# A change to a kernel

A Trainium2 kernel in Tile for eight cores. Each change is traced through the code before it is run; then its result is given, and at the end why.

## The inputs

From the reference program:

~~~python
D_MODEL = 2048
BATCH = 1
SEQ = 512
DEPTH = 1
CHUNK = 64
HEAD_DIM = 128
N_HEADS_SB = 8
N_HEADS_FOX = 8
W_SB = N_HEADS_SB * HEAD_DIM
W_FOX = N_HEADS_FOX * HEAD_DIM
MIX_WIDTH = W_SB + W_FOX
IN_COLS = 3 * W_SB + 3 * W_FOX + N_HEADS_FOX
D_FF = 4 * D_MODEL
Q_BLOCK = 128
EPS = 1e-6
kernel_name = "hybrid_stickbreaking_fox_block"
_drawn_inputs = setup_float32
def setup_float32(seed: int = 0) -> dict:
    key = jax.random.key(0)
    ks = jax.random.split(key, 12)
    f32 = jnp.float32
    x = jax.random.normal(ks[0], (BATCH, SEQ, D_MODEL), f32)
    g_attn = 1.0 + 0.05 * jax.random.normal(ks[1], (DEPTH, D_MODEL), f32)
    w_in = jax.random.normal(ks[2], (DEPTH, D_MODEL, IN_COLS), f32) * D_MODEL ** -0.5
    b_f = jax.random.uniform(ks[3], (DEPTH, N_HEADS_FOX), f32, 1.0, 4.0)
    g_out_sb = 1.0 + 0.05 * jax.random.normal(ks[4], (DEPTH, W_SB), f32)
    g_out_fox = 1.0 + 0.05 * jax.random.normal(ks[5], (DEPTH, W_FOX), f32)
    w_out = jax.random.normal(ks[6], (DEPTH, MIX_WIDTH, D_MODEL), f32) * MIX_WIDTH ** -0.5
    g_mlp = 1.0 + 0.05 * jax.random.normal(ks[7], (DEPTH, D_MODEL), f32)
    w_up = jax.random.normal(ks[8], (DEPTH, D_MODEL, D_FF), f32) * D_MODEL ** -0.5
    w_down = jax.random.normal(ks[9], (DEPTH, D_FF, D_MODEL), f32) * D_FF ** -0.5
    g_final = 1.0 + 0.05 * jax.random.normal(ks[10], (D_MODEL,), f32)
    return {"x": x, "g_attn": g_attn, "w_in": w_in, "b_f": b_f,
            "g_out_sb": g_out_sb, "g_out_fox": g_out_fox, "w_out": w_out,
            "g_mlp": g_mlp, "w_up": w_up, "w_down": w_down, "g_final": g_final}
def setup_float32(seed=0):
    import zlib
    import numpy as np
    out = dict(_drawn_inputs(seed))
    spreads = {}
    factors = {}
    for name, (base, spread) in spreads.items():
        noise = np.random.default_rng([zlib.crc32(name.encode()), seed]).standard_normal(out[name].shape)
        drawn = base * np.exp(spread * noise) if base else spread * noise
        out[name] = __import__('jax').numpy.asarray(drawn.astype(out[name].dtype))
    for name, factor in factors.items():
        out[name] = (out[name] * factor).astype(out[name].dtype)
    return out
def setup_inputs():
    return {k: jnp.asarray(v).astype(jnp.bfloat16) for k, v in setup_float32(0).items()}
~~~

## The kernel

This version passes the check below.

~~~python
import numpy as np
from concourse import mybir, bass
BF = mybir.dt.bfloat16
F32 = mybir.dt.float32
ACT = mybir.ActivationFunctionType
OP = mybir.AluOpType
AX = mybir.AxisListType
EPS = 1e-6
SCALE = 128 ** -0.5
BIG = -1.0e30
def input_shard_spec():
    a = ("core_a", "core_b", "hbm")
    return {"w_up": (None, None, a), "w_down": (None, a, None)}
def kernel(tc, ins, outs):
    nc = tc.nc
    x, w_in, w_out = ins["x"], ins["w_in"], ins["w_out"]
    w_up, w_down = ins["w_up"], ins["w_down"]
    out = outs[0]
    G8 = [list(range(8))]
    sp_pid = nc.sync.partition_id()
    tab = np.zeros((128, 32), np.float32)
    for p in range(128):
        tab[p, p % 16] = 1.0
        tab[p, 16 + p // 8] = 1.0
    tab_d = nc.inline_tensor(tab)
    from contextlib import ExitStack
    es = ExitStack()
    with es:
        cp = es.enter_context(tc.sbuf_pool(name="cp", bufs=1))
        wp = es.enter_context(tc.sbuf_pool(name="wp", bufs=1))
        rp = es.enter_context(tc.sbuf_pool(name="rp", bufs=1))
        sp = es.enter_context(tc.sbuf_pool(name="sp", bufs=2))
        pp = es.enter_context(tc.psum_pool(name="pp", bufs=1))
        def ps(shape, dt=F32):
            return pp.tile(shape, dt, tag="mm", name="mm", bufs=3)
        def pz(shape, dt=F32):
            return pp.tile(shape, dt, tag="pz", name="pz", bufs=3)
        def pt_(shape, dt=F32):
            return pp.tile(shape, dt, tag="pt", name="pt", bufs=2)
        nc.scalar.preload_act_table_set("natural_log_exp_and_others")
        es.enter_context(tc.manual_schedule(engines={mybir.EngineType.PE}))
        early = tc.sbuf_pool(name="early", bufs=1)
        ep = early.__enter__()
        xt = []
        for i in range(4):
            xt.append(ep.tile([128, 2048], BF, name=f"x{i}"))
        def load_x(i):
            nc.sync.dma_start(out=xt[i][:], in_=x[0, i * 128:(i + 1) * 128, :])
        def load_w(dst, col, n=128):
            nc.sync.dma_start(
                out=dst,
                in_=w_in[0, :, bass.ds(sp_pid * n + col, n)].rearrange("(k p) c -> p k c", p=128))
        wq_s = ep.tile([128, 16, 128], BF, name="wq_s")
        wk_s = ep.tile([128, 16, 128], BF, name="wk_s")
        wq_f = ep.tile([128, 16, 128], BF, name="wq_f")
        wk_f = ep.tile([128, 16, 128], BF, name="wk_f")
        wv = ep.tile([128, 16, 257], BF, name="wv")
        load_x(0)
        grow = cp.tile([34, 128], BF, name="grow")
        nc.sync.dma_start(out=grow[0:16, :], in_=ins["g_attn"][0].rearrange("(k p) -> k p", p=128))
        load_x(1)
        load_w(wq_s[:], 0)
        load_x(2)
        load_x(3)
        load_w(wk_s[:], 1024)
        load_w(wv[:, :, 0:128], 2048)
        load_w(wv[:, :, 128:256], 5120)
        load_w(wv[:, :, 256:257], 6144, 1)
        load_w(wq_f[:], 3072)
        load_w(wk_f[:], 4096)
        nc.sync.dma_start(out=grow[16:32, :], in_=ins["g_mlp"][0].rearrange("(k p) -> k p", p=128))
        nc.sync.dma_start(out=grow[32:33, :], in_=ins["g_out_sb"][0:1, bass.ds(sp_pid * 128, 128)])
        nc.sync.dma_start(out=grow[33:34, :], in_=ins["g_out_fox"][0:1, bass.ds(sp_pid * 128, 128)])
        bfr = cp.tile([128, 1], BF, name="bfr")
        nc.sync.dma_start(out=bfr[:], in_=ins["b_f"][0, bass.ds(sp_pid, 1)].partition_broadcast(128))
        tabs = cp.tile([128, 32], F32, name="tabs")
        nc.sync.dma_start(out=tabs[:], in_=tab_d[:])
        wo = wp.tile([128, 2, 2048], BF, name="wo")
        nc.sync.dma_start(out=wo[:, 0, :], in_=w_out[0, bass.ds(sp_pid * 128, 128), :])
        nc.sync.dma_start(out=wo[:, 1, :], in_=w_out[0, bass.ds(sp_pid * 128 + 1024, 128), :])
        xres = []
        for b in range(4):
            t = cp.tile([128, 256], BF, name=f"xres{b}")
            nc.sync.dma_start(out=t[:], in_=x[0, bass.ds(sp_pid * 16 + b * 128, 16), :]
                              .rearrange("t (c d) -> (t c) d", c=8))
            xres.append(t)
        gfin = cp.tile([128, 256], BF, name="gfin")
        nc.sync.dma_start(out=gfin[:], in_=ins["g_final"][:].rearrange("(c d) -> c d", c=8)
                          .unsqueeze(0).to_broadcast([16, 8, 256]))
        wu = []
        for c in range(4):
            t = wp.tile([128, 16, 256], BF, name=f"wu{c}")
            nc.sync.dma_start(out=t[:], in_=w_up[0, :, c * 256:(c + 1) * 256].rearrange("(k p) c -> p k c", p=128))
            wu.append(t)
        g = nc.gpsimd
        ones = cp.tile([128, 512], BF, name="ones")
        g.memset(ones[:], 1.0)
        ident = cp.tile([128, 128], BF, name="ident")
        g.affine_select(out=ident[:], in_=ones[:, 0:128], pattern=[[-1, 128]], compare_op=OP.is_equal,
                        fill=0.0, base=0, channel_multiplier=1)
        epsb = cp.tile([128, 1], F32, name="epsb")
        g.memset(epsb[:], EPS)
        zer = cp.tile([128, 512], BF, name="zer")
        g.memset(zer[:], 0.0)
        nones = cp.tile([128, 512], BF, name="nones")
        g.memset(nones[:], -1.0)
        negm = cp.tile([128, 2, 256], BF, name="negm")
        g.affine_select(out=negm[:], in_=zer[:].rearrange("p (a b) -> p a b", a=2), pattern=[[-128, 2], [1, 256]],
                        compare_op=OP.is_gt, fill=BIG, base=0, channel_multiplier=-1)
        ntri = cp.tile([128, 128], BF, name="ntri")
        g.affine_select(out=ntri[:], in_=nones[:, 0:128], pattern=[[-1, 128]], compare_op=OP.is_ge,
                        fill=0.0, base=0, channel_multiplier=1)
        ntx = cp.tile([128, 512], BF, name="ntx")
        g.affine_select(out=ntx[:], in_=nones[:], pattern=[[1, 512]], compare_op=OP.is_ge,
                        fill=0.0, base=0, channel_multiplier=-1)
        mq = cp.tile([128, 128], BF, name="mq")
        g.affine_select(out=mq[:], in_=zer[:, 0:128], pattern=[[-1, 128]], compare_op=OP.is_ge,
                        fill=BIG, base=0, channel_multiplier=1)
        sel = cp.tile([128, 8, 16, 8], BF, name="sel")
        g.memset(sel[:], 0.0)
        for c in range(8):
            g.tensor_copy(sel[:, c, :, c], tabs[:, 0:16])
        gsum = cp.tile([128, 16, 8], F32, name="gsum")
        g.tensor_copy(gsum[:], tabs[:, 16:32].unsqueeze(2).to_broadcast([128, 16, 8]))
        bf32 = cp.tile([128, 1], F32, name="bf32")
        g.tensor_copy(bf32[:], bfr[:])
        gT = cp.tile([128, 16], F32, name="gT")
        gp = pt_([128, 64], BF)
        nc.tensor.transpose(gp[:, 0:16], grow[0:16, :], ident[0:16, 0:16])
        nc.vector.tensor_copy(gT[:], gp[:, 0:16])
        hT = [ep.tile([128, 16, 256], BF, name=f"hT{h}") for h in range(2)]
        def rstd_of(ss, n):
            lnv = sp.tile([128, 1], F32, tag="lnv", name="lnv", bufs=4)
            nc.scalar.activation(lnv[:], ss, ACT.Ln, bias=epsb[:], scale=1.0 / n)
            r = sp.tile([128, 1], F32, tag="rstd", name="rstd", bufs=4)
            nc.scalar.activation(r[:], lnv[:], ACT.Exp, scale=-0.5)
            return r
        def norm_block(i):
            junk = sp.tile([128, 2048], BF, tag="junk", name="junk", bufs=1)
            ss = sp.tile([128, 1], F32, tag="ss", name="ss", bufs=4)
            if i % 2 == 0:
                nc.scalar.activation(junk[:], xt[i][:], ACT.Square, accum_out=ss[:])
            else:
                nc.vector.scalar_tensor_tensor(out=junk[:], in0=xt[i][:], scalar=1.0, in1=xt[i][:],
                                               op0=OP.mult, op1=OP.mult, accum_out=ss[:])
            r = rstd_of(ss[:], 2048.0)
            nc.vector.tensor_scalar(out=xt[i][:], in0=xt[i][:], scalar1=r[:], scalar2=None, op0=OP.mult)
            h, b = i // 2, i % 2
            for kq in range(2):
                tp = ps([128, 8, 128], BF)
                for k in range(8):
                    kk = kq * 8 + k
                    nc.tensor.transpose(tp[:, k, :], xt[i][:, kk * 128:(kk + 1) * 128], ident[:])
                nc.vector.tensor_tensor(
                    out=hT[h][:, kq * 8:(kq + 1) * 8, b * 128:(b + 1) * 128], in0=tp[:],
                    in1=gT[:, kq * 8:(kq + 1) * 8].unsqueeze(2).to_broadcast([128, 8, 128]), op=OP.mult)
        gT2 = cp.tile([128, 18], F32, name="gT2")
        def gains2():
            gp2 = pt_([128, 64], BF)
            nc.tensor.transpose(gp2[:, 0:34], grow[:, :], ident[0:34, 0:34])
            nc.vector.tensor_copy(gT2[:], gp2[:, 16:34])
        qs = cp.tile([128, 512], BF, name="qs")
        ks = cp.tile([128, 512], BF, name="ks")
        qf = cp.tile([128, 512], BF, name="qf")
        kf = cp.tile([128, 512], BF, name="kf")
        vs = [cp.tile([128, 128], BF, name=f"vs{i}") for i in range(4)]
        vf = [cp.tile([128, 128], BF, name=f"vf{i}") for i in range(4)]
        fl = [cp.tile([128, 2], F32, name=f"fl{h}") for h in range(2)]
        def qkv_t(dst, w, h, scale, eng):
            p = ps([128, 256])
            for k in range(16):
                nc.tensor.matmul(p[:], lhsT=w[:, k, :], rhs=hT[h][:, k, :], start=(k == 0), stop=(k == 15))
            d = dst[:, h * 256:(h + 1) * 256]
            if eng == "a":
                nc.scalar.activation(d, p[:], ACT.Copy, scale=scale)
            else:
                nc.vector.tensor_scalar(out=d, in0=p[:], scalar1=scale, scalar2=None, op0=OP.mult)
        def qkv_v(i):
            h, b = i // 2, i % 2
            p = ps([128, 257])
            for k in range(16):
                nc.tensor.matmul(p[:], lhsT=hT[h][:, k, b * 128:(b + 1) * 128], rhs=wv[:, k, :],
                                 start=(k == 0), stop=(k == 15))
            nc.vector.tensor_copy(vs[i][:], p[:, 0:128])
            nc.scalar.activation(vf[i][:], p[:, 128:256], ACT.Copy)
            nc.vector.tensor_scalar(out=fl[h][:, b:b + 1], in0=p[:, 256:257], scalar1=bf32[:], scalar2=None, op0=OP.add)
        lfb = {}
        def gates(h):
            ab = sp.tile([128, 2], F32, tag="g_ab", name="g_ab")
            nc.scalar.activation(ab[:], fl[h][:], ACT.Abs)
            e = sp.tile([128, 2], F32, tag="g_e", name="g_e")
            nc.scalar.activation(e[:], ab[:], ACT.Exp, scale=-1.0)
            l = sp.tile([128, 2], F32, tag="g_l", name="g_l")
            nc.scalar.activation(l[:], e[:], ACT.Ln, bias=1.0)
            lf = sp.tile([128, 2], F32, tag="g_lf", name="g_lf")
            nc.vector.scalar_tensor_tensor(out=lf[:], in0=fl[h][:], scalar=0.0, in1=l[:], op0=OP.min, op1=OP.subtract)
            hib = sp.tile([128, 2], BF, tag="g_hi", name="g_hi")
            nc.vector.tensor_copy(hib[:], lf[:])
            lo = sp.tile([128, 2], F32, tag="g_lo", name="g_lo")
            nc.vector.tensor_tensor(out=lo[:], in0=lf[:], in1=hib[:], op=OP.subtract)
            for b in range(2):
                i = 2 * h + b
                th = cp.tile([128, 128], BF, name=f"lfh{i}")
                tl = cp.tile([128, 128], BF, name=f"lfl{i}")
                nc.vector.tensor_scalar(out=th[:], in0=ones[:, 0:128], scalar1=lf[:, b:b + 1], scalar2=None, op0=OP.mult)
                nc.vector.tensor_scalar(out=tl[:], in0=ones[:, 0:128], scalar1=lo[:, b:b + 1], scalar2=None, op0=OP.mult)
                lfb[i] = (th, tl)
        mixT = [cp.tile([128, 2, 128], BF, name=f"mixT{i}") for i in range(4)]
        def head_out(i, head, o, rs):
            junk = sp.tile([128, 128], BF, tag="hj", name="hj")
            ss = sp.tile([128, 1], F32, tag="hss", name="hss", bufs=4)
            if rs is None:
                nc.scalar.activation(junk[:], o[:], ACT.Square, accum_out=ss[:])
            else:
                nc.scalar.activation(junk[:], o[:], ACT.Square, scale=rs[:], accum_out=ss[:])
            r = rstd_of(ss[:], 128.0)
            on = sp.tile([128, 128], BF, tag="on", name="on", bufs=4)
            if rs is None:
                nc.vector.tensor_scalar(out=on[:], in0=o[:], scalar1=r[:], scalar2=None, op0=OP.mult)
            else:
                nc.vector.tensor_scalar(out=on[:], in0=o[:], scalar1=r[:], scalar2=rs[:], op0=OP.mult, op1=OP.mult)
            yield
            tp = pt_([128, 128], BF)
            nc.tensor.transpose(tp[:], on[:], ident[:])
            nc.vector.tensor_scalar(out=mixT[i][:, head, :], in0=tp[:], scalar1=gT2[:, 16 + head:17 + head],
                                    scalar2=None, op0=OP.mult)
        def sb(h):
            n2 = h + 1
            q = qs[:, h * 256:(h + 1) * 256]
            zp, hi, lo = [], [], []
            for jp in range(n2):
                z = pz([128, 2, 256])
                nc.tensor.matmul(z[:], lhsT=ident[:],
                                 rhs=(negm[:] if jp == h else zer[:].rearrange("p (a b) -> p a b", a=2)),
                                 start=True, stop=True)
                for jj in range(2):
                    j = 2 * jp + jj
                    nc.tensor.matmul(z[:, jj, :], lhsT=ks[:, j * 128:(j + 1) * 128], rhs=q, start=False, stop=True,
                                     skip_group_check=True)
                zp.append(z)
            for jp in reversed(range(n2)):
                z = zp[jp]
                ab = sp.tile([128, 2, 256], F32, tag="ab", name="ab")
                nc.scalar.activation(ab[:], z[:], ACT.Abs)
                nc.scalar.activation(ab[:], ab[:], ACT.Exp, scale=-1.0)
                nc.scalar.activation(ab[:], ab[:], ACT.Ln, bias=1.0)
                s = sp.tile([128, 2, 256], F32, tag="spl", name="spl")
                nc.vector.scalar_tensor_tensor(out=s[:], in0=z[:], scalar=0.0, in1=ab[:], op0=OP.max, op1=OP.add)
                th = sp.tile([128, 2, 256], BF, tag="sphi", name="sphi", bufs=3)
                nc.vector.tensor_copy(th[:], s[:])
                tl = sp.tile([128, 2, 256], BF, tag="splo", name="splo", bufs=3)
                nc.vector.tensor_tensor(out=tl[:], in0=s[:], in1=th[:], op=OP.subtract)
                hi.insert(0, th)
                lo.insert(0, tl)
            yield
            aT = [None] * n2
            for jp in reversed(range(n2)):
                z = zp[jp]
                for jj in range(2):
                    j = 2 * jp + jj
                    seq = [(jq, t) for jq in range(j, 2 * n2) for t in (hi, lo)]
                    for n, (jq, t) in enumerate(seq):
                        nc.tensor.matmul(z[:, jj, :], lhsT=(ntri[:] if jq == j else nones[:, 0:128]),
                                         rhs=t[jq // 2][:, jq % 2, :], start=False, stop=True,
                                         skip_group_check=True)
                a = sp.tile([128, 2, 256], BF, tag="aT", name="aT", bufs=3)
                nc.scalar.activation(a[:], z[:], ACT.Exp)
                aT[jp] = a
            yield
            gens = []
            for b in range(2):
                i = 2 * h + b
                o = pt_([128, 128])
                for j in range(i + 1):
                    nc.tensor.matmul(o[:], lhsT=aT[j // 2][:, j % 2, b * 128:(b + 1) * 128], rhs=vs[j][:],
                                     start=(j == 0), stop=(j == i))
                gn = head_out(i, 0, o, None)
                next(gn)
                gens.append(gn)
            yield
            for gn in gens:
                fin_gen(gn)
        def fox(i):
            nk = (i + 1) * 128
            z = pz([128, 512])
            nc.tensor.matmul(z[:, 0:nk], lhsT=qf[:, i * 128:(i + 1) * 128], rhs=kf[:, 0:nk], start=True, stop=True)
            for j in range(i + 1):
                for t in range(2):
                    nc.tensor.matmul(z[:, j * 128:nk], lhsT=lfb[j][t][:], rhs=ntx[:, 0:nk - j * 128],
                                     start=False, stop=True, skip_group_check=True)
            nc.tensor.matmul(z[:, i * 128:nk], lhsT=ident[:], rhs=mq[:], start=False, stop=True, skip_group_check=True)
            nm = sp.tile([128, 1], F32, tag="nm", name="nm")
            nc.vector.tensor_reduce(out=nm[:], in_=z[:, 0:nk], axis=AX.X, op=OP.max, negate=True)
            p = sp.tile([128, 512], BF, tag="pf", name="pf")
            s = sp.tile([128, 1], F32, tag="psm", name="psm")
            nc.scalar.activation(p[:, 0:nk], z[:, 0:nk], ACT.Exp, bias=nm[:], accum_out=s[:])
            rs = sp.tile([128, 1], F32, tag="prs", name="prs")
            nc.vector.reciprocal(rs[:], s[:])
            yield
            tp = pt_([128, 4, 128], BF)
            for j in range(i + 1):
                nc.tensor.transpose(tp[:, j, :], p[:, j * 128:(j + 1) * 128], ident[:])
            pT = sp.tile([128, 4, 128], BF, tag="pT", name="pT")
            nc.vector.tensor_copy(pT[:, 0:i + 1, :], tp[:, 0:i + 1, :])
            yield
            o = pt_([128, 128])
            for j in range(i + 1):
                nc.tensor.matmul(o[:], lhsT=pT[:, j, :], rhs=vf[j][:], start=(j == 0), stop=(j == i))
            gn = head_out(i, 1, o, rs)
            next(gn)
            yield
            fin_gen(gn)
        def fin_gen(gn):
            for _ in gn:
                pass
        rcv = [rp.tile([128, 2048], BF, name=f"rcv{b}") for b in range(4)]
        hh = [rp.tile([128, 2, 8, 16, 16], BF, name=f"hh{h}") for h in range(2)]
        x1 = [cp.tile([128, 256], F32, name=f"x1_{b}") for b in range(4)]
        r2 = [cp.tile([128, 1], F32, name=f"r2_{b}") for b in range(4)]
        def a2a(cc, sem, dst, src):
            inc = cc.remote_dma_broadcast_einops(dst[:], src[:], remote_sem=sem, rearrange="R (S t) f -> S (R t) f")
            cc.wait_inc(sem, inc, acquire=[dst[:]])
        def evac4(pt, banks):
            for c in range(4):
                if c % 2 == 0:
                    nc.scalar.activation(pt[:, c * 512:(c + 1) * 512], banks[c][:], ACT.Copy)
                else:
                    nc.vector.tensor_copy(pt[:, c * 512:(c + 1) * 512], banks[c][:])
        def outproj(cc, i):
            banks = []
            for c in range(4):
                p = ps([128, 512])
                for hd in range(2):
                    nc.tensor.matmul(p[:], lhsT=mixT[i][:, hd, :], rhs=wo[:, hd, c * 512:(c + 1) * 512],
                                     start=(hd == 0), stop=(hd == 1))
                banks.append(p)
            pt = sp.tile([128, 2048], BF, tag="part", name="part", bufs=2)
            evac4(pt, banks)
            a2a(cc, cc.sems[i], rcv[i], pt)
        def sum8(rc):
            y = pz([128, 256])
            for c in range(8):
                nc.tensor.matmul(y[:], lhsT=sel[:, c, :, :], rhs=rc[:, c * 256:(c + 1) * 256], start=(c == 0), stop=(c == 7))
            return y
        def gsq(src):
            junk = sp.tile([128, 256], BF, tag="j2", name="j2")
            ss = sp.tile([128, 1], F32, tag="ss2", name="ss2")
            nc.scalar.activation(junk[:], src, ACT.Square, accum_out=ss[:])
            gs = pt_([128, 1])
            nc.tensor.matmul(gs[:], lhsT=gsum[:].rearrange("p a b -> p (a b)"), rhs=ss[:], start=True, stop=True)
            return gs
        def mid(cc, i):
            h, b = i // 2, i % 2
            y = sum8(rcv[i])
            nc.vector.tensor_tensor(out=x1[i][:], in0=y[:], in1=xres[i][:], op=OP.add)
            xb = sp.tile([128, 256], BF, tag="xb", name="xb")
            nc.scalar.activation(xb[:], x1[i][:], ACT.Copy)
            tp = pt_([128, 2, 128], BF)
            for hf in range(2):
                nc.tensor.transpose(tp[:, hf, :], xb[:, hf * 128:(hf + 1) * 128], ident[:])
            xs = sp.tile([128, 16, 16], BF, tag="xs", name="xs")
            nc.vector.tensor_tensor(
                out=xs[:].rearrange("p (c a) t -> p a t c", a=2),
                in0=tp[:].rearrange("p a (t c) -> p a t c", c=8),
                in1=gT2[:, 0:16].rearrange("p (c a) -> p a c", a=2).unsqueeze(2).to_broadcast([128, 2, 16, 8]),
                op=OP.mult)
            inc = cc.remote_dma_broadcast_einops(hh[h][:, b].rearrange("p r k t -> p r (k t)"),
                                                 xs[:].rearrange("p k t -> p (k t)"),
                                                 remote_sem=cc.sems[4 + i], repeat="R p f -> S p R f")
            cc.wait_inc(cc.sems[4 + i], inc, acquire=[hh[h][:, b].rearrange("p r k t -> p r (k t)")])
            gs = gsq(x1[i][:])
            v = sp.tile([128, 1], F32, tag="v2", name="v2")
            nc.vector.tensor_scalar(out=v[:], in0=gs[:], scalar1=1.0 / 2048, scalar2=EPS, op0=OP.mult, op1=OP.add)
            nc.vector.reciprocal(r2[i][:], v[:])
        def up(h):
            u = []
            for f in range(8):
                p = ps([128, 256])
                for k in range(16):
                    nc.tensor.matmul(p[:], lhsT=wu[f // 2][:, k, (f % 2) * 128:(f % 2 + 1) * 128],
                                     rhs=hh[h][:, :, :, k, :], start=(k == 0), stop=(k == 15))
                r = sp.tile([128, 256], BF, tag="ur", name="ur", bufs=3)
                nc.scalar.activation(r[:], p[:], ACT.Relu)
                t = sp.tile([128, 256], BF, tag="u", name="u", bufs=12)
                nc.vector.tensor_tensor(out=t[:], in0=r[:], in1=r[:], op=OP.mult)
                u.append(t)
            return u
        def down(cc, i, u, rcv2):
            b = i % 2
            banks = []
            for c in range(4):
                p = ps([128, 512])
                for f in range(8):
                    nc.tensor.matmul(p[:], lhsT=u[f][:, b * 128:(b + 1) * 128], rhs=wd[f // 2][:, f % 2, c * 512:(c + 1) * 512],
                                     start=(f == 0), stop=(f == 7))
                banks.append(p)
            pt = sp.tile([128, 2048], BF, tag="part", name="part", bufs=2)
            evac4(pt, banks)
            a2a(cc, cc.sems[i], rcv2[i], pt)
        def final(cc, i, rcv2, fin):
            y = sum8(rcv2[i])
            xo = sp.tile([128, 256], F32, tag="xo", name="xo")
            nc.vector.scalar_tensor_tensor(out=xo[:], in0=y[:], scalar=r2[i][:], in1=x1[i][:], op0=OP.mult, op1=OP.add)
            gs = gsq(xo[:])
            r = rstd_of(gs[:], 2048.0)
            fo = sp.tile([128, 256], BF, tag="fo", name="fo")
            nc.vector.scalar_tensor_tensor(out=fo[:], in0=xo[:], scalar=r[:], in1=gfin[:], op0=OP.mult, op1=OP.mult)
            inc = cc.remote_dma_broadcast_einops(fin[i][:], fo[:], remote_sem=cc.sems[4 + i], repeat="R p f -> S p R f")
            cc.wait_inc(cc.sems[4 + i], inc, acquire=[fin[i][:]])
            nc.sync.dma_start(
                out=out[0, i * 128:(i + 1) * 128, :].rearrange("(r t) (c d) -> (t c) r d", r=8, c=8),
                in_=fin[i][:])
        with tc.collective(replica_groups=G8, shared_outs=[t[:] for t in rcv] + [t[:] for t in hh], sems=8) as cc:
            norm_block(0)
            norm_block(1)
            qkv_t(qs, wq_s, 0, SCALE, "a")
            norm_block(2)
            norm_block(3)
            gains2()
            qkv_t(qs, wq_s, 1, SCALE, "a")
            qkv_t(ks, wk_s, 0, 1.0, "v")
            s0 = sb(0)
            next(s0)
            qkv_t(ks, wk_s, 1, 1.0, "v")
            s1 = sb(1)
            next(s1)
            qkv_v(0)
            qkv_v(1)
            gates(0)
            next(s0)
            qkv_v(2)
            next(s1)
            qkv_v(3)
            gates(1)
            next(s0)
            qkv_t(qf, wq_f, 0, SCALE, "a")
            next(s1)
            fin_gen(s0)
            qkv_t(kf, wk_f, 0, 1.0, "v")
            fin_gen(s1)
            f0, f1 = fox(0), fox(1)
            qkv_t(qf, wq_f, 1, SCALE, "a")
            next(f0)
            next(f1)
            qkv_t(kf, wk_f, 1, 1.0, "v")
            next(f0)
            next(f1)
            f2, f3 = fox(2), fox(3)
            next(f2)
            next(f0)
            next(f1)
            next(f3)
            fin_gen(f0)
            fin_gen(f1)
            next(f2)
            outproj(cc, 0)
            next(f3)
            next(f2)
            outproj(cc, 1)
            next(f3)
            fin_gen(f2)
            fin_gen(f3)
            mid(cc, 0)
            outproj(cc, 2)
            mid(cc, 1)
            outproj(cc, 3)
            mid(cc, 2)
            mid(cc, 3)
        early.__exit__(None, None, None)
        lp = es.enter_context(tc.sbuf_pool(name="lp", bufs=1))
        wd = []
        for c in range(4):
            t = lp.tile([128, 2, 2048], BF, name=f"wd{c}")
            nc.sync.dma_start(out=t[:], in_=w_down[0, c * 256:(c + 1) * 256, :].rearrange("(k p) c -> p k c", p=128))
            wd.append(t)
        rcv2 = rcv
        fin = [lp.tile([128, 8, 256], BF, name=f"fin{b}") for b in range(4)]
        with tc.collective(replica_groups=G8, shared_outs=[t[:] for t in rcv2] + [t[:] for t in fin], sems=8) as cc:
            u0 = up(0)
            down(cc, 0, u0, rcv2)
            down(cc, 1, u0, rcv2)
            u1 = up(1)
            final(cc, 0, rcv2, fin)
            final(cc, 1, rcv2, fin)
            down(cc, 2, u1, rcv2)
            down(cc, 3, u1, rcv2)
            final(cc, 2, rcv2, fin)
            final(cc, 3, rcv2, fin)
~~~

## The check

Each version is built for the chip and then run in the instruction-level simulator with its race detector on. The run must end, and the outputs must be finite and agree with the reference within bounds. A version can fail by a data race, a semaphore race, a deadlock, NaN or inf, wrong values, a read of memory that it has not written, or a refusal by the build. The simulator fills memory that was never written with NaN and refuses most reads of bytes that still belong to an earlier tile. Tile gives a tile its slot at its first write; tiles of one tag take their slots in the order in which the code first writes them, while other ready work may be reordered; a deadlock over slots is found when the kernel is built.

## Change 1, to the kernel above

~~~diff
--- before.py
+++ after.py
@@ -63,16 +63,16 @@
         load_x(2)
         load_x(3)
         load_w(wk_s[:], 1024)
-        load_w(wv[:, :, 0:128], 2048)
-        load_w(wv[:, :, 128:256], 5120)
-        load_w(wv[:, :, 256:257], 6144, 1)
-        load_w(wq_f[:], 3072)
-        load_w(wk_f[:], 4096)
         nc.sync.dma_start(out=grow[16:32, :], in_=ins["g_mlp"][0].rearrange("(k p) -> k p", p=128))
         nc.sync.dma_start(out=grow[32:33, :], in_=ins["g_out_sb"][0:1, bass.ds(sp_pid * 128, 128)])
         nc.sync.dma_start(out=grow[33:34, :], in_=ins["g_out_fox"][0:1, bass.ds(sp_pid * 128, 128)])
         bfr = cp.tile([128, 1], BF, name="bfr")
         nc.sync.dma_start(out=bfr[:], in_=ins["b_f"][0, bass.ds(sp_pid, 1)].partition_broadcast(128))
+        load_w(wq_f[:], 3072)
+        load_w(wk_f[:], 4096)
+        load_w(wv[:, :, 0:128], 2048)
+        load_w(wv[:, :, 128:256], 5120)
+        load_w(wv[:, :, 256:257], 6144, 1)
         tabs = cp.tile([128, 32], F32, name="tabs")
         nc.sync.dma_start(out=tabs[:], in_=tab_d[:])
         wo = wp.tile([128, 2, 2048], BF, name="wo")
@@ -97,6 +97,11 @@
         g.memset(ones[:], 1.0)
         ident = cp.tile([128, 128], BF, name="ident")
         g.affine_select(out=ident[:], in_=ones[:, 0:128], pattern=[[-1, 128]], compare_op=OP.is_equal,
+                        fill=0.0, base=0, channel_multiplier=1)
+        onesf = cp.tile([128, 128], F32, name="onesf")
+        g.memset(onesf[:], 1.0)
+        identf = cp.tile([128, 128], F32, name="identf")
+        g.affine_select(out=identf[:], in_=onesf[:], pattern=[[-1, 128]], compare_op=OP.is_equal,
                         fill=0.0, base=0, channel_multiplier=1)
         epsb = cp.tile([128, 1], F32, name="epsb")
         g.memset(epsb[:], EPS)
@@ -135,16 +140,10 @@
             r = sp.tile([128, 1], F32, tag="rstd", name="rstd", bufs=4)
             nc.scalar.activation(r[:], lnv[:], ACT.Exp, scale=-0.5)
             return r
+        rr = [None] * 4
+        rb = cp.tile([128, 512], F32, name="rb")
+        rbs = cp.tile([128, 512], F32, name="rbs")
         def norm_block(i):
-            junk = sp.tile([128, 2048], BF, tag="junk", name="junk", bufs=1)
-            ss = sp.tile([128, 1], F32, tag="ss", name="ss", bufs=4)
-            if i % 2 == 0:
-                nc.scalar.activation(junk[:], xt[i][:], ACT.Square, accum_out=ss[:])
-            else:
-                nc.vector.scalar_tensor_tensor(out=junk[:], in0=xt[i][:], scalar=1.0, in1=xt[i][:],
-                                               op0=OP.mult, op1=OP.mult, accum_out=ss[:])
-            r = rstd_of(ss[:], 2048.0)
-            nc.vector.tensor_scalar(out=xt[i][:], in0=xt[i][:], scalar1=r[:], scalar2=None, op0=OP.mult)
             h, b = i // 2, i % 2
             for kq in range(2):
                 tp = ps([128, 8, 128], BF)
@@ -154,6 +153,21 @@
                 nc.vector.tensor_tensor(
                     out=hT[h][:, kq * 8:(kq + 1) * 8, b * 128:(b + 1) * 128], in0=tp[:],
                     in1=gT[:, kq * 8:(kq + 1) * 8].unsqueeze(2).to_broadcast([128, 8, 128]), op=OP.mult)
+            junk = sp.tile([128, 2048], BF, tag="part", name="part", bufs=2)
+            ss = sp.tile([128, 1], F32, tag="ss", name="ss", bufs=4)
+            nc.scalar.activation(junk[:], xt[i][:], ACT.Square, accum_out=ss[:])
+            lnv = sp.tile([128, 1], F32, tag="lnv", name="lnv", bufs=4)
+            nc.scalar.activation(lnv[:], ss[:], ACT.Ln, bias=epsb[:], scale=1.0 / 2048)
+            r = cp.tile([128, 1], F32, name=f"rr{i}")
+            nc.scalar.activation(r[:], lnv[:], ACT.Exp, scale=-0.5)
+            rr[i] = r
+        def norm_bcast(i):
+            dg = sp.tile([128, 128], F32, tag="dg", name="dg")
+            nc.vector.tensor_scalar(out=dg[:], in0=identf[:], scalar1=rr[i][:], scalar2=None, op0=OP.mult)
+            p = pt_([128, 128])
+            nc.tensor.matmul(p[:], lhsT=onesf[:], rhs=dg[:], start=True, stop=True)
+            nc.vector.tensor_copy(rb[:, i * 128:(i + 1) * 128], p[:])
+            nc.vector.tensor_scalar(out=rbs[:, i * 128:(i + 1) * 128], in0=p[:], scalar1=SCALE, scalar2=None, op0=OP.mult)
         gT2 = cp.tile([128, 18], F32, name="gT2")
         def gains2():
             gp2 = pt_([128, 64], BF)
@@ -166,24 +180,22 @@
         vs = [cp.tile([128, 128], BF, name=f"vs{i}") for i in range(4)]
         vf = [cp.tile([128, 128], BF, name=f"vf{i}") for i in range(4)]
         fl = [cp.tile([128, 2], F32, name=f"fl{h}") for h in range(2)]
-        def qkv_t(dst, w, h, scale, eng):
+        def qkv_t(dst, w, h, sc):
             p = ps([128, 256])
             for k in range(16):
                 nc.tensor.matmul(p[:], lhsT=w[:, k, :], rhs=hT[h][:, k, :], start=(k == 0), stop=(k == 15))
-            d = dst[:, h * 256:(h + 1) * 256]
-            if eng == "a":
-                nc.scalar.activation(d, p[:], ACT.Copy, scale=scale)
-            else:
-                nc.vector.tensor_scalar(out=d, in0=p[:], scalar1=scale, scalar2=None, op0=OP.mult)
+            nc.vector.tensor_tensor(out=dst[:, h * 256:(h + 1) * 256], in0=p[:],
+                                    in1=(rbs if sc else rb)[:, h * 256:(h + 1) * 256], op=OP.mult)
         def qkv_v(i):
             h, b = i // 2, i % 2
             p = ps([128, 257])
             for k in range(16):
                 nc.tensor.matmul(p[:], lhsT=hT[h][:, k, b * 128:(b + 1) * 128], rhs=wv[:, k, :],
                                  start=(k == 0), stop=(k == 15))
-            nc.vector.tensor_copy(vs[i][:], p[:, 0:128])
-            nc.scalar.activation(vf[i][:], p[:, 128:256], ACT.Copy)
-            nc.vector.tensor_scalar(out=fl[h][:, b:b + 1], in0=p[:, 256:257], scalar1=bf32[:], scalar2=None, op0=OP.add)
+            nc.vector.tensor_scalar(out=fl[h][:, b:b + 1], in0=p[:, 256:257], scalar1=rr[i][:], scalar2=bf32[:],
+                                    op0=OP.mult, op1=OP.add)
+            nc.vector.tensor_scalar(out=vs[i][:], in0=p[:, 0:128], scalar1=rr[i][:], scalar2=None, op0=OP.mult)
+            nc.scalar.activation(vf[i][:], p[:, 128:256], ACT.Copy, scale=rr[i][:])
         lfb = {}
         def gates(h):
             ab = sp.tile([128, 2], F32, tag="g_ab", name="g_ab")
@@ -354,7 +366,8 @@
             y = sum8(rcv[i])
             nc.vector.tensor_tensor(out=x1[i][:], in0=y[:], in1=xres[i][:], op=OP.add)
             xb = sp.tile([128, 256], BF, tag="xb", name="xb")
-            nc.scalar.activation(xb[:], x1[i][:], ACT.Copy)
+            nc.vector.tensor_copy(xb[:], x1[i][:])
+            yield
             tp = pt_([128, 2, 128], BF)
             for hf in range(2):
                 nc.tensor.transpose(tp[:, hf, :], xb[:, hf * 128:(hf + 1) * 128], ident[:])
@@ -368,12 +381,12 @@
                                                  xs[:].rearrange("p k t -> p (k t)"),
                                                  remote_sem=cc.sems[4 + i], repeat="R p f -> S p R f")
             cc.wait_inc(cc.sems[4 + i], inc, acquire=[hh[h][:, b].rearrange("p r k t -> p r (k t)")])
+            yield
             gs = gsq(x1[i][:])
             v = sp.tile([128, 1], F32, tag="v2", name="v2")
             nc.vector.tensor_scalar(out=v[:], in0=gs[:], scalar1=1.0 / 2048, scalar2=EPS, op0=OP.mult, op1=OP.add)
             nc.vector.reciprocal(r2[i][:], v[:])
-        def up(h):
-            u = []
+        def up(h, u):
             for f in range(8):
                 p = ps([128, 256])
                 for k in range(16):
@@ -384,7 +397,7 @@
                 t = sp.tile([128, 256], BF, tag="u", name="u", bufs=12)
                 nc.vector.tensor_tensor(out=t[:], in0=r[:], in1=r[:], op=OP.mult)
                 u.append(t)
-            return u
+                yield
         def down(cc, i, u, rcv2):
             b = i % 2
             banks = []
@@ -401,6 +414,7 @@
             y = sum8(rcv2[i])
             xo = sp.tile([128, 256], F32, tag="xo", name="xo")
             nc.vector.scalar_tensor_tensor(out=xo[:], in0=y[:], scalar=r2[i][:], in1=x1[i][:], op0=OP.mult, op1=OP.add)
+            yield
             gs = gsq(xo[:])
             r = rstd_of(gs[:], 2048.0)
             fo = sp.tile([128, 256], BF, tag="fo", name="fo")
@@ -413,59 +427,78 @@
         with tc.collective(replica_groups=G8, shared_outs=[t[:] for t in rcv] + [t[:] for t in hh], sems=8) as cc:
             norm_block(0)
             norm_block(1)
-            qkv_t(qs, wq_s, 0, SCALE, "a")
+            qkv_t(qs, wq_s, 0, 1)
+            norm_bcast(0)
+            norm_bcast(1)
             norm_block(2)
             norm_block(3)
+            qkv_t(qs, wq_s, 1, 1)
             gains2()
-            qkv_t(qs, wq_s, 1, SCALE, "a")
-            qkv_t(ks, wk_s, 0, 1.0, "v")
+            norm_bcast(2)
+            norm_bcast(3)
+            qkv_t(ks, wk_s, 0, 0)
             s0 = sb(0)
+            qkv_t(ks, wk_s, 1, 0)
             next(s0)
-            qkv_t(ks, wk_s, 1, 1.0, "v")
             s1 = sb(1)
+            qkv_t(qf, wq_f, 0, 1)
             next(s1)
+            next(s0)
+            qkv_t(qf, wq_f, 1, 1)
+            qkv_t(kf, wk_f, 0, 0)
+            next(s1)
+            qkv_t(kf, wk_f, 1, 0)
             qkv_v(0)
             qkv_v(1)
             gates(0)
             next(s0)
+            f0, f1, f2, f3 = [fox(i) for i in range(4)]
             qkv_v(2)
-            next(s1)
+            next(f0)
+            next(f1)
+            fin_gen(s0)
             qkv_v(3)
             gates(1)
-            next(s0)
-            qkv_t(qf, wq_f, 0, SCALE, "a")
-            next(s1)
-            fin_gen(s0)
-            qkv_t(kf, wk_f, 0, 1.0, "v")
-            fin_gen(s1)
-            f0, f1 = fox(0), fox(1)
-            qkv_t(qf, wq_f, 1, SCALE, "a")
             next(f0)
             next(f1)
-            qkv_t(kf, wk_f, 1, 1.0, "v")
+            next(s1)
             next(f0)
             next(f1)
-            f2, f3 = fox(2), fox(3)
             next(f2)
-            next(f0)
-            next(f1)
             next(f3)
             fin_gen(f0)
             fin_gen(f1)
+            fin_gen(s1)
+            outproj(cc, 0)
             next(f2)
-            outproj(cc, 0)
             next(f3)
+            outproj(cc, 1)
             next(f2)
-            outproj(cc, 1)
             next(f3)
+            m0, m1, m2, m3 = [mid(cc, i) for i in range(4)]
+            next(m0)
             fin_gen(f2)
             fin_gen(f3)
-            mid(cc, 0)
             outproj(cc, 2)
-            mid(cc, 1)
+            next(m0)
+            next(m1)
             outproj(cc, 3)
-            mid(cc, 2)
-            mid(cc, 3)
+            next(m1)
+            fin_gen(m0)
+            fin_gen(m1)
+            u0 = []
+            g0 = up(0, u0)
+            next(g0)
+            next(m2)
+            next(g0)
+            next(m2)
+            next(m3)
+            next(g0)
+            next(m3)
+            fin_gen(m2)
+            next(g0)
+            fin_gen(m3)
+            fin_gen(g0)
         early.__exit__(None, None, None)
         lp = es.enter_context(tc.sbuf_pool(name="lp", bufs=1))
         wd = []
@@ -476,13 +509,20 @@
         rcv2 = rcv
         fin = [lp.tile([128, 8, 256], BF, name=f"fin{b}") for b in range(4)]
         with tc.collective(replica_groups=G8, shared_outs=[t[:] for t in rcv2] + [t[:] for t in fin], sems=8) as cc:
-            u0 = up(0)
             down(cc, 0, u0, rcv2)
             down(cc, 1, u0, rcv2)
-            u1 = up(1)
-            final(cc, 0, rcv2, fin)
-            final(cc, 1, rcv2, fin)
+            u1 = []
+            g1 = up(1, u1)
+            e0, e1, e2, e3 = [final(cc, i, rcv2, fin) for i in range(4)]
+            next(g1)
+            next(e0)
+            next(g1)
+            fin_gen(e0)
+            next(e1)
+            next(g1)
+            fin_gen(e1)
+            fin_gen(g1)
             down(cc, 2, u1, rcv2)
             down(cc, 3, u1, rcv2)
-            final(cc, 2, rcv2, fin)
-            final(cc, 3, rcv2, fin)
+            fin_gen(e2)
+            fin_gen(e3)
~~~

### Trace

**Step 1. Hunks in order.**
- Loads: `wv`, `wq_f`, `wk_f` move behind the `grow` and `bfr` loads on the sync queue. The destinations are unchanged.
- New `onesf` and `identf`, [128,128] F32, pool `cp`, GpSimd.
- `rr`, `rb`, `rbs`: two [128,512] F32 tiles in `cp`, with no write at that place.
- `norm_block`: no scaling of `xt`; junk moves to tag `part`; the result goes to `rr{i}`.
- New `norm_bcast(i)`: tag `dg`, one `pt` bank; writes columns `i*128..` of `rb` and `rbs`.
- `qkv_t`: evacuates with `tensor_tensor` against `rb` or `rbs`.
- `qkv_v`: scales by `rr[i]`.
- `mid`, `up`, `final` become generators; `mid` copies `xb` on VectorE.
- Both collective bodies are reordered; `up(0)` moves into the first one.

**Step 2. Loads.** Every moved load keeps its own destination, and each reader (`qkv_v`, `qkv_t` on `wq_f` and `wk_f`, `gates` through `fl`) still comes later in the code. `g.tensor_copy(bf32[:], bfr[:])` also follows its load. Only timing changes.

**Step 3. Are the new constants legal?** `g.memset(onesf[:], 1.0)` and `affine_select` into `identf` work on SBUF, F32 to F32. GpSimd touches no PSUM here. `identf[p, c]` is 1 where p − c equals 0, by the same pattern as `ident`. Both are written before any `norm_bcast`.

**Step 4. Arithmetic of `norm_block` and `norm_bcast`.** `hT` now holds x·g without the row factor. `rr[i]` is exp(−0.5·ln(ss/2048 + eps)), as before. In `norm_bcast`, `dg[k, n]` is r[k] on the diagonal, and the matmul gives out[m, n] = Σ_k 1·dg[k, n] = r[n], so every partition receives r along the token columns. `q[:, t]` times r[t] is the right scaling for the transposed layout, and `rbs` also folds in `SCALE`. Output is 128 fp32 columns, 512 bytes, inside one 2 KiB bank. The two VectorE readers of `p` each have one PSUM input. In `qkv_t`, `in0=p[:]` is PSUM and `in1` SBUF, again one PSUM input, which the Trainium skill's PSUM page requires of VectorE.

**Step 5. Who writes `rbs` before its first read?** The tiles are created by `rb = cp.tile(...)` and `rbs = cp.tile(...)`, with no memset. The only writers are the last two lines of `norm_bcast`:
`nc.vector.tensor_copy(rb[:, i * 128:(i + 1) * 128], p[:])` and
`nc.vector.tensor_scalar(out=rbs[:, i * 128:(i + 1) * 128], ...)`.

The body runs:
`norm_block(0)`, `norm_block(1)`, `qkv_t(qs, wq_s, 0, 1)`, `norm_bcast(0)`, `norm_bcast(1)`.

First trip: `qkv_t(qs, wq_s, 0, 1)` is a plain function, with no `yield`, so its lines are issued at the call. With `sc` = 1 and `h` = 0 its last instruction reads `in1=rbs[:, 0:256]`. At that point no instruction writing `rbs` has been traced: `norm_block` writes only `hT`, junk, `ss`, `lnv` and `rr`.

Could the scheduler move `norm_bcast(0)` in front of the read? Dependencies are taken from the order in which accesses are traced. A read traced first and a write traced second form a write-after-read, which holds the write behind the read. The reordering freedom of VectorE therefore cannot repair this; it is bound the wrong way round. The read of 256 columns, 1024 bytes per partition, meets a tile with no first write at all, hence without a slot given by one.

**Step 6. The second trip.** `norm_block(2)`, `norm_block(3)`, `qkv_t(qs, wq_s, 1, 1)`, then `gains2()`, `norm_bcast(2)`, `norm_bcast(3)`. The read is `rbs[:, 256:512]`; by now columns 0 to 255 have been written, 256 to 511 have not. It is the same fault on the other half. Later trips, `qkv_t(ks, wk_s, 0, 0)` onward, follow all four broadcasts and read written bytes. `qkv_v` reads `rr[i]`, which `norm_block(i)` has filled.

**Step 7. Do the slots hold in the remaining order?** `pz` has 3: `sb(0)` takes 1, `sb(1)` takes 2, and all are freed by the Exp of the second stage before `next(f0)`. `on` has 4: `s1` holds 2, `f0` and `f1` 2, and `fin_gen(f0)`, `fin_gen(f1)`, `fin_gen(s1)` come before `f2` takes another. `pf`, `pT` and `prs` have 2 each: `f0` and `f1` finish their third stage before `f2` starts. `aT`, `sphi` and `splo` have 3 for 3 users. No cycle appears.

**Step 8. Gates and heads.** `next(f0)` and `next(f1)` need `lfb[0]` and `lfb[1]`, made by `gates(0)` above them. `f2` and `f3` start below `gates(1)`. The third `next(s0)` reads `vs[0]` and `vs[1]`, after `qkv_v(1)`; the third `next(s1)` reads up to `vs[3]`, after `qkv_v(3)`. These close.

**Step 9. `mid` and `up`.** `g0` reads `hh[0]`; both `wait_inc` calls with `acquire` for blocks 0 and 1 are issued by the second `next(m0)` and the second `next(m1)`, before `next(g0)`. `u` has 12 slots, and `u1` begins after both `down` calls on `u0`, so slots come free. `final` reads `r2[i]`, written when each `m` generator is finished in the first block.

**Step 10. Space.** The `junk` tag leaves (4 KiB); `rb`, `rbs`, `onesf`, `identf` and two `dg` add about 6 KiB. The growth is small.

**Step 11. Weighing.** The unwritten read of `rbs` in the first `qkv_t` holds on every schedule, and it is met before anything else of note. It could show as NaN in `qs`, or as a scheduling refusal because the tile has no slot, but the first event is a read of bytes never written. The forecast is a failure of that kind.

Verdict before the run: it reads memory that it has not written, or goes out of bounds (chance of passing: 3 in 100).

### Result

The version read memory that it had not written, or went out of bounds.

~~~text
concourse.bass_interp.WorkerFailure: Worker process crashed during simulation: 1 (exit code 1), 2 (exit code 1), 3 (exit code 1), 4 (exit code 1), 5 (exit code 1), 6 (exit code 1), 7 (exit code 1), 8 (exit code 1)
Worker 1 raised RuntimeError: Attempt to read data for sbuf tensor rbs_215 (id: 46) accessed memory that's uninitialized
(The other workers' errors are in this exception's `raised`, and on stderr.)
~~~

## Trying a fix

Step 5 found this: the message's `rbs_215` is the tile `rbs`, read by `qkv_t(qs, wq_s, 0, 1)` before `norm_bcast(0)` and `norm_bcast(1)`. Step 6 names the same slip for columns 256 to 511. Both reads need their broadcasts traced first.

~~~diff
--- before.py
+++ after.py
@@ -428,13 +428,13 @@
             norm_block(0)
             norm_block(1)
-            qkv_t(qs, wq_s, 0, 1)
             norm_bcast(0)
             norm_bcast(1)
+            qkv_t(qs, wq_s, 0, 1)
             norm_block(2)
             norm_block(3)
+            norm_bcast(2)
+            norm_bcast(3)
             qkv_t(qs, wq_s, 1, 1)
             gains2()
-            norm_bcast(2)
-            norm_bcast(3)
             qkv_t(ks, wk_s, 0, 0)
             s0 = sb(0)
~~~

Each half of `rbs` is now written before its first read, and `rr[i]` exists before its broadcast. No tile is added. The short `pt` users free their banks through VectorE copies, so the two slots cannot lock, and TensorE merely waits for `dg`. The remaining risk is a fault hidden behind the first one, in the generators or the reordered collectives; the recount of `pz`, `on`, `u` and the `mid` order shows none. Chance of passing: 88 in 100.

The patched version passed the check.

The pass confirms that both halves of `rbs` are now written before they are read, and that no further fault stops the check; the patched version was not run on a chip. It cures the fault. It also changes TensorE's order, which follows the code: the matmuls of each `qs` projection now stand behind the broadcasts that it needs. Issuing those broadcasts between the projection's matmuls and its `tensor_tensor` would keep the matmuls ahead. Neither of the two moves was tested alone.

## Why change 1 failed

The deciding rule is Tile's: dependencies follow the order in which the code issues the accesses, so a write issued after a read is held behind it and cannot supply it. Before the change no such tile existed: `norm_block` scaled `xt` itself before the transposes, and `qkv_t` used a constant. A chip would be harmed: `qs` would be scaled by whatever bytes lay in that part of SBUF.

The trace in hindsight. Steps 5 and 6 decided it and hold: together they cover both halves of `rbs`, and the patched version issues the broadcasts ahead of both calls. Step 5's list of what `norm_block` writes leaves out the PSUM tile `tp`, which has no part in the fault.

Step 11 left open NaN in `qs` or a refusal over the slot. The result settles both: the build went through, and the simulator stopped at the read itself. Steps 7 to 9, on slots, gates and `hh`, concern lines that the patch leaves alone, and the patched version passed.

To carry over. When a change defers a scale factor to a tile that a later helper fills, check at every call that the helper is issued before the instruction reading the tile, column range by column range; the scheduler keeps a read traced first ahead of the write.
